# Transformer trunk: windowed and memory attention, Fourier mixing, squared-ReLU feed-forward network

A Trainium2 kernel in Tile, and a series of changes to it. Each change is traced through the code, then its result is given.

The kernel normalises and projects 256-row groups, computes a Fourier mixing branch, runs windowed and memory attention over pairs of 128-row blocks, and ends with a feed-forward network over three 768-row chunks. Most matrix products split each fp32 operand into a high and a low part and sum three matmuls in PSUM; transposes also run on the tensor engine. The feed-forward part walks steps `(c, j, q)`, with `presum` three steps and `presplit` two steps ahead of `product`, while `slices` of the previous `j` accumulate into `acc`. At the end of each chunk but the last a tail loop interleaves 24 slices with `build`, which prepares the next chunk's operands. Tile orders engines and DMAs by tile dependencies, and the `bufs` of each tag bound how far work runs ahead.

## The inputs

The reference program's inputs, by name, type and shape:

~~~text
x_prompt: float32 [1, 2048, 1024]
x_sample: float32 [1, 256, 1024]
mem_prompt: float32 [1, 256, 1024]
mem_sample: float32 [1, 256, 1024]
g_mix: float32 [1, 1024]
w_in: float32 [1, 1024, 1280]
g_mem: float32 [1, 1024]
w_mem_kv: float32 [1, 1024, 512]
sinks: float32 [1, 8]
g_grp: float32 [1, 1024]
w_out: float32 [1, 1024, 1024]
g_ffn: float32 [1, 1024]
w_ff1: float32 [1, 1024, 4096]
w_ff2: float32 [1, 4096, 1024]
g_final: float32 [1024]
~~~

## The kernel

This version passes the check below. Parts that the changes do not touch are left out, as marked.

~~~python
from contextlib import ExitStack
from itertools import chain
import numpy as np
import concourse.bass as bass
import concourse.tile as tile
from concourse import mybir
from concourse._compat import with_exitstack
F32 = mybir.dt.float32
F32R = mybir.dt.float32r
BF16 = mybir.dt.bfloat16
AF = mybir.ActivationFunctionType
ALU = mybir.AluOpType
AX = mybir.AxisListType
PSUM = bass.MemoryType.PSUM
DRAM = bass.MemoryType.DRAM
P = 128
D = 1024
KT = D // P
S0, S1 = 2048, 256
T = S0 + S1
NB0, NB1 = S0 // P, S1 // P
NBLK = NB0 + NB1
NH, NMH, HD = 8, 4, 64
NQ = NH + NMH
INW = 1280
FF = 4096
NF = FF // P
EPS = 1e-6
BIG = 1e30
CH = 768
NCH = T // CH
CT = CH // P
C1, C2, C3 = (float(np.cos(np.pi / 8)), float(np.sqrt(0.5)), float(np.sin(np.pi / 8)))
def _split(a):
    a = np.ascontiguousarray(a, dtype=np.float32)
    u = a.view(np.uint32).astype(np.uint64)
    u = (u + 0x7FF + ((u >> 12) & 1)) & 0xFFFFF000
    h = u.astype(np.uint32).view(np.float32)
    return h, (a - h).astype(np.float32)
def _tables():
    ident = np.eye(P, dtype=np.float32)
    a = np.arange(P)
    c = np.arange(3 * P)
    dist = np.abs(c[None, :] - P - a[:, None]).astype(np.float32)
    slopes = np.exp2(-np.arange(1, NH + 1, dtype=np.float32))
    bias = np.where(dist[:, None, :] <= P, slopes[None, :, None] * dist[:, None, :], np.float32(BIG))
    bias = np.ascontiguousarray(bias.astype(np.float32))
    ch = np.arange(HD)
# ... lines 49 to 56 left out
    seq = np.zeros((11, P, 2, P))
    s2 = np.arange(P)[:, None]
    t2 = np.arange(P)[None, :]
    for i in range(11):
        if i < 9:
            n, r, t1 = S0, 16, i
        else:
            n, r, t1 = S1, 2, i - 9
        ang = 2 * np.pi * ((s2 * (t1 + r * t2)) % n) / n
# ... lines 66 to 71 left out
def _channel_order():
    lo, mid, hi = [], [], []
    for m in range(2):
        for g in range(2):
            b = (2 * m + g) * HD
            lo += [b + d for d in range(1, 32)]
            hi += [b + HD - d for d in range(1, 32)]
        b = 2 * m * HD
        mid += [b, b + HD, b + 32, b + HD + 32]
    return np.array(lo + mid + hi)
@with_exitstack
def trunk(ctx, tc, x, mem, w_in, w_mem, w_out, w1, w2, g_mix, g_mem, g_grp, g_ffn,
          g_final, sinks, ident_d, bias_d, cdft_d, seq_d, y):
    nc = tc.nc
    pe, act, dve, pool, sp = nc.tensor, nc.scalar, nc.vector, nc.gpsimd, nc.sync
    def mm(out, lhsT, rhs, start, stop):
        pe.matmul(out, lhsT, rhs, start=start, stop=stop)
    def hi_of(out, src, scale=1.0):
        act.activation(out, src, AF.Copy, scale=scale)
    def lo_of(out, src, hi, eng=None):
        (eng or dve).tensor_tensor(out=out, in0=src, in1=hi.bitcast(F32), op=ALU.subtract)
    cpool = ctx.enter_context(tc.tile_pool(name="consts", bufs=1))
    dpool = ctx.enter_context(tc.tile_pool(name="scratch", bufs=1, space=DRAM))
    ident = cpool.tile([P, P], F32, name="ident")
    sp.dma_start(ident, ident_d)
    mhalf = cpool.tile([P, 4], F32, name="mhalf")
    dve.memset(mhalf, -0.5)
    Qd = dpool.tile([NBLK, P, NQ, P], F32R, name="Qd")
    Kd = dpool.tile([P, 2, 2, T], F32R, name="Kd")
    Vd = dpool.tile([NBLK, P, 2, 2, HD], F32R, name="Vd")
    Kmd = dpool.tile([2, P, NMH, 2, 2 * P], F32R, name="Kmd")
    Vmd = dpool.tile([2, P, 2, NMH, 2, HD], F32R, name="Vmd")
    Yd0 = dpool.tile([S0, 2 * P], F32, name="Yd0")
    Yd1 = dpool.tile([S1, 2 * P], F32, name="Yd1")
    X2d = dpool.tile([T, D], F32, name="X2d")
    def rstd_of(st, width):
        pool.tensor_scalar(out=st, in0=st, scalar1=1.0 / width, scalar2=EPS, op0=ALU.mult, op1=ALU.add)
        pool.tensor_tensor(out=st, in0=st, in1=mhalf[:, 0:st.shape[1]], op=ALU.pow)
    def region(stack, side, name, bufs=1, space=None):
        kw = {} if space is None else {"space": space}
        return stack.enter_context(tc.tile_pool(name=name, bufs=bufs, side=side, reuse_waits="tile", **kw))
    left, right = ExitStack(), ExitStack()
    if True:
# ... lines 115 to 119 left out
        cdft = apool.tile([P, 2, P], F32R, name="cdft")
        def stage4k(name):
            return apool.tile([P, D], F32, tag="x", bufs=4, name=name)
        def norm(xs, gbc, name):
            for i, xt in enumerate(xs):
                jk = apool.tile([P, D], BF16, tag="Ks", bufs=1, name=f"jk_{name}_{i}")
                st = apool.tile([P, 1], F32, tag="st", bufs=4, name=f"st_{name}_{i}")
                act.activation(jk, xt, AF.Square, accum_out=st)
                rstd_of(st, D)
                dve.scalar_tensor_tensor(out=xt, in0=xt, scalar=st, in1=gbc, op0=ALU.mult, op1=ALU.mult)
        def transposed(xs, name):
            hh, hl = [], []
            for kp in range(KT // 2):
                ps = pst.tile([P, 2, 2, P], F32, tag="t", name=f"tp_{name}_{kp}")
# ... lines 134 to 137 left out
                h = apool.tile([P, 2, 2, P], F32R, tag="hT", bufs=11, name=f"hh_{name}_{kp}")
                l = apool.tile([P, 2, 2, P], F32R, tag="hT", bufs=11, name=f"hl_{name}_{kp}")
# ... lines 140 to 145 left out
        def proj_T(ps, wh, wl, hh, hl):
            for k in range(KT):
                mm(ps, wh(k), hh[k], k == 0, False)
                mm(ps, wh(k), hl[k], False, False)
                mm(ps, wl(k), hh[k], False, k == KT - 1)
        def proj_N(ps, wh, wl, hh, hl, i):
            t = slice(i * P, (i + 1) * P)
            for k in range(KT):
                mm(ps, hh[k][:, t], wh(k), k == 0, False)
                mm(ps, hh[k][:, t], wl(k), False, False)
                mm(ps, hl[k][:, t], wh(k), False, k == KT - 1)
        def loads(src, name):
            xs = []
            for i in range(2):
                xt = stage4k(f"x_{name}_{i}")
                sp.dma_start(xt, src[i * P:(i + 1) * P, :])
                xs.append(xt)
            return xs
        def stage(i, name):
            if i % 2:
                return stage4k(name)
            return apool.tile([P, D], F32, tag="Qs", bufs=2, name=name)
        mem0 = loads(mem[0:256, :], "m0")
        gmem = fpool.tile([P, D], F32, tag="F8", bufs=5, name="gmem")
# ... lines 170 to 172 left out
        for kq in range(2):
            wm.append([fpool.tile([P, 4, 512], F32R, tag="F8", bufs=5, name=f"wm{c}_{kq}") for c in "hl"])
# ... lines 175 to 182 left out
        def wmem(c, lo, hi):
            return lambda k: wm[k // 4][c][:, k % 4, lo:hi]
        def mem_kv(r, hh, hl):
            for m in range(2):
                ps = psm.tile([P, 256], F32, tag="m", name=f"km_{r}_{m}")
                proj_T(ps, wmem(0, m * P, (m + 1) * P), wmem(1, m * P, (m + 1) * P), hh, hl)
                kt = fpool.tile([P, 2, 256], F32R, tag="Mh", bufs=2, name=f"kms_{r}_{m}")
# ... lines 190 to 195 left out
            for i in range(2):
                ps = psm.tile([P, 256], F32, tag="m", name=f"vm_{r}_{i}")
                proj_N(ps, wmem(0, 256, 512), wmem(1, 256, 512), hh, hl, i)
                vt = fpool.tile([P, NMH, 2, HD], F32R, tag="Ml", bufs=2, name=f"vms_{r}_{i}")
# ... lines 200 to 207 left out
        win = [[apool.tile([P, INW], F32R, name=f"win{c}_{k}") for c in "hl"] for k in range(KT)]
        gmix = apool.tile([P, D], F32, name="gmix")
        x0 = None
        for i in range(10):
            s = stage(i, f"wins_{i}")
# ... lines 213 to 215 left out
            if i < 8:
# ... lines 217 to 219 left out
                lo_of(wl[:, 0:D], s, wh[:, 0:D])
            else:
                k0 = (i - 8) * 4
                sv = s.rearrange("p (k n) -> p k n", k=4)
# ... lines 224 to 228 left out
        mem_kv(1, *mt1)
        pool.dma_start(cdft, cdft_d)
        def winc(c, lo, hi):
            return lambda k: win[k][c][:, lo:hi]
        def f8(name):
            return fpool.tile([P, 8, 2 * P], F32, tag="F8", bufs=5, name=name)
        TT = dve.tensor_tensor
        def add(o, a, b):
            TT(out=o, in0=a, in1=b, op=ALU.add)
        def sub(o, a, b):
            TT(out=o, in0=a, in1=b, op=ALU.subtract)
        X = f8("X")
        fe, fo, fab, ffg = f8("fe"), f8("fo"), f8("fab"), f8("ffg")
        def odd(j):
            sub(ffg[:, j - 1], fo[:, j], fo[:, 8 - j])
            add(ffg[:, j + 2], fo[:, j], fo[:, 8 - j])
        def quarter(j):
            add(fab[:, j:j + 2], fe[:, j:j + 2], fe[:, j + 4:j + 6])
            sub(fab[:, j + 4:j + 6], fe[:, j:j + 2], fe[:, j + 4:j + 6])
        X1 = fpool.tile([P, 2, 2 * P], F32, name="X1")
        ready = {}
        def fetch(g):
            if g < 9:
                ready[g] = x0 if g == 0 else loads(x[g * 256:(g + 1) * 256, :], f"x{g}")
        def channel_mix(g, u, xg):
            pg = psg.tile([P, 2, 2, P], F32, tag="g", name=f"pg_{g}")
            for i in range(2):
                for m in range(2):
                    t = slice(i * P, (i + 1) * P)
                    mm(pg[:, i, m], u[0][:, m, t], cdft[:, 0], True, False)
                    mm(pg[:, i, m], u[0][:, m, t], cdft[:, 1], False, False)
                    mm(pg[:, i, m], u[1][:, m, t], cdft[:, 0], False, True)
            dst = X[:, g * 2:g * 2 + 2] if g < 4 else xg
            act.activation(dst, pg.rearrange("p i m c -> p i (m c)"), AF.Copy)
            if 4 <= g < 8:
                js = slice(2 * (g - 4), 2 * (g - 4) + 2)
# ... lines 265 to 273 left out
        def values(g, vT):
            vt = apool.tile([P, 2, 2, 2, HD], F32R, tag="Vs", bufs=1, name=f"vs_{g}")
            pv = pst.tile([P, 2, P], F32, tag="t", name=f"pv_{g}")
            for i in range(2):
                pe.transpose(pv[:, i], vT[:, i * P:(i + 1) * P], ident)
            psv = pv.rearrange("p i (v d) -> p i v d", v=2)
            hi_of(vt[:, :, :, 0], psv)
            lo_of(vt[:, :, :, 1], psv, vt[:, :, :, 0])
            sp.dma_start(Vd[2 * g:2 * g + 2].rearrange("b p v l d -> p b (v l d)").bitcast(F32),
                         vt.rearrange("p b v l d -> p b (v l d)").bitcast(F32))
        def group(g, side=None):
            hh, hl = ready.pop(g)
            fetch(g + 1)
            cs = slice(g * 256, (g + 1) * 256)
            post = None
            for mp in (3, 2, 0, 1, 4):
                if mp == 1 and g < 8:
                    norm(ready[g + 1], gmix, f"x{g + 1}")
                if mp == 4 and g < 8:
                    ready[g + 1] = transposed(ready[g + 1], f"x{g + 1}")
                ps = psm.tile([P, 2, 256], F32, tag="m", name=f"pj_{g}_{mp}")
# ... lines 295 to 297 left out
                if post:
                    post()
                    post = None
                if mp == 3:
                    xg = None
                    if g >= 4:
                        xg = X1 if g == 8 else fpool.tile([P, 2, 2 * P], F32, tag="xg", bufs=1, name=f"xg_{g}")
                    u = [apool.tile([P, 2, 256], F32R, tag=f"u{c}", bufs=1, name=f"u{c}_{g}") for c in "hl"]
# ... lines 306 to 308 left out
                elif mp == 2:
                    vT = apool.tile([P, 256], F32, tag="vT", bufs=1, name=f"vT_{g}")
                    act.activation(vT, ps[:, 1], AF.Copy)
                    kt = apool.tile([P, 2, 256], F32R, tag="Ks", bufs=1, name=f"ks_{g}")
                    hi_of(kt[:, 0], ps[:, 0])
# ... lines 314 to 319 left out
                else:
                    q = apool.tile([P, 2, 2, 2, P], F32R, tag="Qs", bufs=2, name=f"q_{g}_{mp}")
                    qv = q.rearrange("p b j e t -> p e j b t")
                    pv = ps.rearrange("p j (b t) -> p j b t", b=2)
                    for e in range(2):
                        a = slice(e * HD, (e + 1) * HD)
                        o = slice((1 - e) * HD, (2 - e) * HD)
                        for j in range(2):
                            act.activation(qv[a, e, j], pv[a, j], AF.Copy, scale=-0.125)
                            dve.scalar_tensor_tensor(out=qv[o, e, j], in0=pv[a, j], scalar=-0.125,
                                                     in1=qv[a, e, j].bitcast(F32), op0=ALU.mult, op1=ALU.subtract)
# ... lines 331 to 338 left out
        ggf = fpool.tile([P, 256], F32, name="ggf")
        sp.dma_start(ggf, g_grp[512:768].partition_broadcast(P))
        def axpy(o, a, c, b, op):
            dve.scalar_tensor_tensor(out=o, in0=a, scalar=c, in1=b, op0=ALU.mult, op1=op)
        def spectrum(ti, M, full, nrev):
            seq = apool.tile([P, 2, 2, 2, P], F32R, tag="x", bufs=4, name=f"seq_{ti}")
            pool.dma_start(seq[:, 0:nrev], seq_d[ti, :, 0:nrev])
            n = 2 if full else 1
            Mh = fpool.tile([P, 2, 2, P], F32R, tag="Mh", bufs=2, name=f"Mh_{ti}")
            Ml = fpool.tile([P, 2, 2, P], F32R, tag="Ml", bufs=2, name=f"Ml_{ti}")
            hi_of(Mh[:, 0:n], M[:, 0:n])
            lo_of(Ml[:, 0:n], M[:, 0:n], Mh[:, 0:n])
            po = psg.tile([P, 2, 2, P], F32, tag="g", name=f"po_{ti}")
# ... lines 352 to 362 left out
        def spread(ti, po, nrev, outs):
            yr = fpool.tile([P, 2, 256], F32, tag="yr", bufs=2, name=f"yr_{ti}")
            qs = fpool.tile([P, 2, 2, 62], F32, tag="qs", bufs=1, name=f"qs_{ti}")
# ... lines 366 to 373 left out
            st = fpool.tile([P, 2], F32, tag="fst", bufs=2, name=f"fst_{ti}")
            for r in range(nrev):
                jk = fpool.tile([P, 256], BF16, tag="fjk", bufs=1, name=f"fjk_{ti}_{r}")
# ... lines 377 to 381 left out
        def fourier():
# ... lines 383 to 402 left out
            def cols(t):
                return t.rearrange("p (m c) -> p m c", m=2)
            YA, YB = f8("YA"), f8("YB")
            YS = fpool.tile([P, 2, 2 * P], F32, name="YS")
            def place(t1):
                if t1 > 8:
                    return [YS[:, t1 - 9]]
                rows = [t1, 16 - t1] if 0 < t1 < 8 else [t1]
                return [(YA if t < 8 else YB)[:, t % 8] for t in rows]
            A, B = slice(0, 66), slice(66, 128)
            def mtile(ti):
                return fpool.tile([P, 2, 2, P], F32, tag="M", bufs=2, name=f"M_{ti}")
            def comb(u, v, op):
                return lambda out, c, eng: eng.tensor_tensor(out=out, in0=cols(u)[:, :, c], in1=cols(v)[:, :, c], op=op)
            def lin(u, s, v, op):
                return lambda out, c, eng: axpy(out, cols(u)[:, :, c], s, cols(v)[:, :, c], op)
            def scal(u, s):
                return lambda out, c, eng: act.activation(out, cols(u)[:, :, c], AF.Copy, scale=s)
            PL, MI = ALU.add, ALU.subtract
            def pair(t1, re, ni_pos, ni_neg):
                M = mtile(t1)
                re(M[:, 0, :, A], A, dve)
                re(M[:, 1, :, B], B, pool)
                ni_pos(M[:, 0, :, B], B, pool)
                ni_neg(M[:, 1, :, A], A, dve)
                return M
            def real(ti, a0, a1, op):
                M = mtile(ti)
                TT(out=M[:, 0].rearrange("p m c -> p (m c)"), in0=a0, in1=a1, op=op)
                return M
# ... lines 433 to 445 left out
            ]
            waiting = None
            act.activation(cv, cv, AF.Copy, scale=C2)
            for ti, build in plan:
                M = build()
                full = 0 < ti < 8
                po = spectrum(ti, M, full, 2 if full else 1)
                if waiting:
                    spread(*waiting)
                waiting = (ti, po, 2 if full else 1, place(ti))
                if ti == 10:
                    spread(*waiting)
# ... lines 458 to 474 left out
    if True:
# ... lines 476 to 481 left out
        bias = ip.tile([P, NH, 3 * P], BF16, name="bias")
        pool.dma_start(bias, bias_d)
        nsink = ip.tile([P, NH], F32, name="nsink")
        sp.dma_start(nsink, sinks.partition_broadcast(P))
        dve.tensor_scalar(out=nsink, in0=nsink, scalar1=-1.0, scalar2=0.0, op0=ALU.mult, op1=ALU.add)
        def load_pair(b0):
# ... lines 488 to 492 left out
            kk = ip.tile([P, 2, 2, 4 * P], F32R, tag="kk", bufs=2, name=f"kb_{b0}")
            sp.dma_start(kk[:, :, :, 0:nk * P].bitcast(F32), Kd[:, :, :, ka * P:kz * P].bitcast(F32))
            vv = ip.tile([P, 4, 2, 2, HD], F32R, tag="vv", bufs=2, name=f"vb_{b0}")
            pair = []
            for b in (b0, b0 + 1):
                q = ip.tile([P, NQ, P], F32R, tag="q", bufs=3, name=f"qb_{b}")
# ... lines 499 to 504 left out
                stt = ip.tile([P, 40], F32, tag="stats", bufs=4, name=f"stats_{b}")
# ... lines 506 to 508 left out
        def load_mem(r):
            km = ip.tile([P, NMH, 2, 2 * P], F32R, tag="km", bufs=1, name=f"km_{r}")
            sp.dma_start(km.bitcast(F32), Kmd[r].bitcast(F32))
            vm = ip.tile([P, 2, NMH, 2, HD], F32R, tag="vm", bufs=1, name=f"vm_{r}")
            sp.dma_start(vm.bitcast(F32), Vmd[r].bitcast(F32))
            memkv[r] = (km, vm)
        def ptile(name):
            return ip.tile([P, 512], F32, tag="p", bufs=4, name=name)
        def a_win(B, u):
            b, st, n, c0 = B["b"], B["st"], B["nk"] * P, B["c0"]
            s = ps_s.tile([P, 3 * P], F32, tag="s", name=f"s_{b}_{u}")
# ... lines 520 to 523 left out
            dve.tensor_tensor_reduce(out=p[:, 0:n], in0=s[:, 0:n], in1=bias[:, u, c0:c0 + n],
                                     scale=1.0, scalar=nsink[:, u:u + 1], op0=ALU.add, op1=ALU.min,
                                     accum_out=st[:, u:u + 1])
            act.activation(p[:, 0:n], p[:, 0:n], AF.Exp, bias=st[:, u:u + 1], scale=-1.0,
                           accum_out=st[:, 12 + u:13 + u])
            return p
        def a_mem(pair, h):
            b0 = pair[0]["b"]
            km, _ = memkv[pair[0]["r"]]
            s = ps_s.tile([P, 2, 256], F32, tag="s", name=f"sm_{b0}_{h}")
            p = ptile(f"pm_{b0}_{h}")
            for i, B in enumerate(pair):
                for l in range(2):
                    mm(s[:, i], B["q"][:, NH + h], km[:, h, l], l == 0, l == 1)
            for i, B in enumerate(pair):
                st, o = B["st"], NH + h
                dve.tensor_reduce(out=st[:, o:o + 1], in_=s[:, i], axis=AX.X, op=ALU.min)
                act.activation(p[:, i * 256:(i + 1) * 256], s[:, i], AF.Exp, bias=st[:, o:o + 1], scale=-1.0,
                               accum_out=st[:, 12 + o:13 + o])
            return p
        def b_win(B, u, p):
            b, nk = B["b"], B["nk"]
            t = ps_t.tile([P, 4, P], F32, tag="t", name=f"t_{b}_{u}")
            for j in range(nk):
                pe.transpose(t[:, j], p[:, j * P:(j + 1) * P], ident)
            if u % 4 == 0:
                B["pt", u // 4] = [bp.tile([P, 3, 4, P], F32R, tag=f"pt{c}", bufs=2, name=f"pt{c}_{b}_{u}") for c in "hl"]
            h, l = (x[:, 0:nk, u % 4] for x in B["pt", u // 4])
            hi_of(h, t[:, 0:nk])
            lo_of(l, t[:, 0:nk], h)
        def b_mem(pair, h, p):
            b0 = pair[0]["b"]
            t = ps_t.tile([P, 2, 2, P], F32, tag="t", name=f"tm_{b0}_{h}")
            for j in range(2):
                for i in range(2):
                    pe.transpose(t[:, j, i], p[:, i * 256 + j * P:i * 256 + (j + 1) * P], ident)
            mh = bp.tile([P, 2, 256], F32R, tag="pmh", bufs=2, name=f"pmh_{b0}_{h}")
            ml = bp.tile([P, 2, 256], F32R, tag="pml", bufs=2, name=f"pml_{b0}_{h}")
            tv = t.rearrange("p j i t -> p j (i t)")
            hi_of(mh, tv)
            lo_of(ml, tv, mh)
            return mh, ml
        def evac_o(po, name):
            ot = bp.tile([P, 4, P], F32, tag="ot", bufs=2, name=name)
            act.activation(ot, po, AF.Copy)
            return ot
        def combine(B, heads, srcs, name):
            st, yt = B["st"], B["y"]
            po = ps_o.tile([P, 4, 2, HD], F32, tag="o", name=name)
            for i, src in enumerate(srcs):
                pe.transpose(po[:, i].rearrange("p l d -> p (l d)"), src, ident)
            ol = bp.tile([P, 4, HD], F32, tag="ol", bufs=2, name=f"l{name}")
            act.activation(ol, po[:, :, 1], AF.Copy)
            c0 = heads * HD if heads < NH else 768
            ys = yt[:, c0:c0 + 256].rearrange("p (h d) -> p h d", d=HD)
            TT(out=ol, in0=po[:, :, 0], in1=ol, op=ALU.add)
            TT(out=ys, in0=ol, in1=st[:, 12 + heads:16 + heads].unsqueeze(2).to_broadcast([P, 4, HD]), op=ALU.mult)
        def recip(B, a, n):
            st = B["st"]
            dve.reciprocal(out=st[:, 12 + a:12 + a + n], in_=st[:, 12 + a:12 + a + n])
        def c_win(B, kv):
            b, st = B["b"], B["st"]
            h, l = B.pop(("pt", kv))
            po = ps_o.tile([P, 4, P], F32, tag="o", name=f"ot_{b}_{kv}")
# ... lines 588 to 596 left out
            sub(st[:, es], st[:, hs], nsink[:, hs])
            act.activation(st[:, es], st[:, es], AF.Exp)
            add(st[:, 12 + 4 * kv:16 + 4 * kv], st[:, 12 + 4 * kv:16 + 4 * kv], st[:, es])
            recip(B, 4 * kv, 4)
# ... lines 601 to 603 left out
        def ytile(B):
            if "y" in B:
                return
            b = B["b"]
            B["y"] = bp.tile([P, D], F32, tag="y", bufs=3, name=f"y_{b}")
        def yload(B):
            b = B["b"]
            src = Yd1[(b - NB0) * P:(b - NB0 + 1) * P] if B["r"] else Yd0[b * P:(b + 1) * P]
            sp.dma_start(B["y"][:, 512:768], src)
        def c_mem(pair, h, mh, ml):
            b0 = pair[0]["b"]
            vm = memkv[pair[0]["r"]][1]
            if h % 2 == 0:
                pair[0]["mo"] = ps_o.tile([P, 2, 256], F32, tag="o", name=f"otm_{b0}_{h}")
# ... lines 618 to 624 left out
            if h < 3:
                return None
            ots = pair[0]["ot"]
            def fin():
                for i, B in enumerate(pair):
                    ytile(B)
                    recip(B, NH, NMH)
                    combine(B, NH, [ots[g // 2][:, (g % 2) * 2 + i] for g in range(4)], f"om_{B['b']}")
                    normalise(B, 768, 256, 25)
            return fin
        def normalise(B, c0, w, si):
            b, st = B["b"], B["st"]
            ys = B["y"][:, c0:c0 + w]
            jk = bp.tile([P, 512], BF16, tag="ol", bufs=2, name=f"jk_{b}_{si}")
            act.activation(jk[:, 0:w], ys, AF.Square, accum_out=st[:, si:si + 1])
            rstd_of(st[:, si:si + 1], w)
            dve.scalar_tensor_tensor(out=ys, in0=ys, scalar=st[:, si:si + 1], in1=wctx["g"][:, c0:c0 + w],
                                     op0=ALU.mult, op1=ALU.mult)
        def stage_e(B):
            b = B["b"]
            B["yT"] = []
            for g in range(2):
                t = ps_t.tile([P, 4, P], F32, tag="t", name=f"ty_{b}_{g}")
                for j in range(4):
                    pe.transpose(t[:, j], B["y"][:, (4 * g + j) * P:(4 * g + j + 1) * P], ident)
                h = bp.tile([P, 4, P], F32R, tag="yth", bufs=3, name=f"yth_{b}_{g}")
                l = bp.tile([P, 4, P], F32R, tag="ytl", bufs=3, name=f"ytl_{b}_{g}")
                hi_of(h, t)
                lo_of(l, t, h)
                B["yT"].append((h, l))
        wo = []
        wctx = {}
        def open_out():
            wctx["g"] = bp.tile([P, D], F32, name="ggrp")
            sp.dma_start(wctx["g"], g_grp.partition_broadcast(P))
            for k in range(KT):
                wh = bp.tile([P, D], F32R, name=f"woh_{k}")
                wl = bp.tile([P, D], F32R, name=f"wol_{k}")
                s = bp.tile([P, D], F32, tag="xr", bufs=2, name=f"wos_{k}")
                sp.dma_start(s, w_out[k * P:(k + 1) * P, :])
                hi_of(wh, s)
                lo_of(wl, s, wh, pool if k % 2 else dve)
                wo.append((wh, wl))
        def outproj(B):
            b = B["b"]
            xt = bp.tile([P, D], F32, tag="xr", bufs=2, name=f"xr_{b}")
            sp.dma_start(xt, x[b * P:(b + 1) * P, :])
            for n in range(2):
                ps = ps_p.tile([P, 512], F32, tag="p", name=f"op_{b}_{n}")
# ... lines 674 to 686 left out
        def drain(n):
            while n > 0 and feed:
                try:
                    next(feed[0])
                    n -= 1
                except StopIteration:
                    feed.pop(0)
# ... lines 694 to 698 left out
        NU = 2 * NH + NMH
# ... lines 700 to 702 left out
        LA, LB = 2, 3
        def at(n, f):
            later.setdefault(n, []).append(f)
        def done(B):
            normalise(B, 0, 512, 24)
        def start_out(B):
            stage_e(B)
            feed.append(outproj(B))
        n = 0
        while n < len(units) + LB or later:
            if n < len(units):
                kind, b0, i, h = units[n]
                if n % NU == (10 if n < NU else 2) and b0 + 2 < NBLK:
                    pairs[b0 + 2] = load_pair(b0 + 2)
                if kind == "m" and b0 == NB0 and h == 0:
                    load_mem(1)
                pend_a[n] = a_win(pairs[b0][i], h) if kind == "w" else a_mem(pairs[b0], h)
            m = n - LA
            if 0 <= m < len(units):
                kind, b0, i, h = units[m]
                if kind == "w":
                    b_win(pairs[b0][i], h, pend_a.pop(m))
                else:
                    pend_b[m] = b_mem(pairs[b0], h, pend_a.pop(m))
            m = n - LB
            if 0 <= m < len(units):
                kind, b0, i, h = units[m]
                if kind == "w" and h % 4 == 3:
                    B = pairs[b0][i]
# ... lines 732 to 752 left out
    if True:
        lp = region(left, "left", "ffn_l")
        rp = region(right, "right", "ffn_r")
        ps_h = region(right, "right", "ps_fh", 1, PSUM)
        ps_t = region(left, "left", "ps_ft", 2, PSUM)
        ps_y = region(left, "left", "ps_fy", 2, PSUM)
        HC = CH // 2
        NJ = NF // 2
        KH = KT // 2
        gffnT = lp.tile([P, KT], F32, name="gffnT")
        sp.dma_start(gffnT, g_ffn)
        gfin = rp.tile([P, D], F32, name="gfin")
        sp.dma_start(gfin, g_final.partition_broadcast(P))
        def granule(name, src):
            t = lp.tile([P, 512], F32, tag="raw", bufs=10, name=name)
            if src is not None:
                sp.dma_start(t, src)
            return t
        def sums(name):
            return lp.tile([P, 5 * P], F32, tag="sum", bufs=3, name=name)
        def norm_load(c, i):
            r0 = c * CH + i * P
            return [granule(f"xs{n}_{c}_{i}", X2d[r0:r0 + P, n * 512:(n + 1) * 512]) for n in range(2)]
        def norm_tile(xs, c, i):
            st = rp.tile([P, 2], F32, tag="fst", bufs=4, name=f"fs_{c}_{i}")
            for n in range(2):
                jk = rp.tile([P, 512], BF16, tag="fjk", bufs=1, name=f"fj{n}_{c}_{i}")
                act.activation(jk, xs[n], AF.Square, accum_out=st[:, n:n + 1])
            pool.tensor_tensor(out=st[:, 0:1], in0=st[:, 0:1], in1=st[:, 1:2], op=ALU.add)
            rstd_of(st[:, 0:1], D)
            for n in range(2):
                act.activation(xs[n], xs[n], AF.Copy, scale=st[:, 0:1])
        def build(XT, c):
            q1, q2 = [], []
            def push(unit):
# ... lines 788 to 792 left out
                if q1:
                    i, k, R = q1.pop(0)
                    S = sums(f"S_{c}_{i}_{k}").rearrange("p (o t) -> p o t", o=5)
                    pool.tensor_tensor(out=S[:, 0], in0=R[:, 2], in1=R[:, 3], op=ALU.add)
                    pool.tensor_tensor(out=S[:, 1], in0=R[:, 0], in1=R[:, 3], op=ALU.subtract)
                    pool.tensor_tensor(out=S[:, 2], in0=R[:, 1], in1=R[:, 2], op=ALU.subtract)
                    pool.tensor_tensor(out=S[:, 3:5], in0=R[:, 0:2], in1=R[:, 2:4], op=ALU.add)
                    h, l = (x[:, :, k, i * P:(i + 1) * P] for x in XT)
                    hi_of(h[:, 0:2], R[:, 2:4])
                    lo_of(l[:, 0:2], R[:, 2:4], h[:, 0:2])
                    q2.append((i, k, S))
                if unit:
                    i, k, xa, xb = unit
                    t = ps_t.tile([P, 4, P], F32, tag="t", name=f"tf_{c}_{i}_{k}")
                    ks = slice(k * P, (k + 1) * P)
                    for o, xx in enumerate((xb[0], xa[1], xa[0], xb[1])):
                        pe.transpose(t[:, o], xx[:, ks], ident)
                    R = granule(f"R_{c}_{i}_{k}", None).rearrange("p (o t) -> p o t", o=4)
                    for o in range(2):
                        act.activation(R[:, o::2], t[:, o::2], AF.Copy, scale=gffnT[:, o * KH + k:o * KH + k + 1])
                    q1.append((i, k, R))
            H2 = CT // 2
# ... lines 815 to 818 left out
            for i in range(H2):
# ... lines 820 to 822 left out
                for k in range(KH):
                    push((i, k, xl[i], xl[i + H2]))
                    if i + 1 < H2 and k in (1, 2):
                        o = i + 1 + (k - 1) * H2
                        norm_tile(xl[o], c, o)
                    yield
            push(None)
            yield
            push(None)
        def make_xt(c):
            XT = [lp.tile([P, 7, KH, HC], F32R, name=f"XT{q}_{c}", tag=f"XT{q}", bufs=1) for q in "hl"]
            return XT, build(XT, c)
        PROD = {1: ((0, 3, ALU.add), 2), 2: ((2, 3, ALU.add), 0), 3: ((0,), 3), 4: ((3,), 4),
                5: ((0, 1, ALU.add), 1), 6: ((2, 0, ALU.subtract), 5), 7: ((1, 3, ALU.subtract), 6)}
        ORDER = (1, 4, 5, 2, 3, 7, 6)
        steps = [(c, j, q) for c in range(NCH) for j in range(NJ) for q in ORDER]
        raw, summed, ops, w2t = {}, {}, {}, {}
        def w1_load(c, j):
            for a in (0, 3, 1, 2):
                raw[c, j, a] = granule(f"w1_{c}_{j}_{a}", w1[j, a])
        def w2_load(c, j):
            raw[c, j, "w2"] = [[granule(f"w2_{c}_{j}_{n}_{q}", w2[2 * j + q, :, n * 512:(n + 1) * 512])
                                for q in range(2)] for n in range(2)]
        def w2_split(c, j, n):
            out = []
            for q in range(2):
                s = raw[c, j, "w2"][n][q]
                h = rp.tile([P, 512], F32R, tag="w2h", bufs=6, name=f"w2h_{c}_{j}_{n}_{q}")
                l = rp.tile([P, 512], F32R, tag="w2l", bufs=6, name=f"w2l_{c}_{j}_{n}_{q}")
                hi_of(h, s)
                lo_of(l, s, h, pool)
                out.append((h, l))
            w2t[c, j, n] = out
        def presum(s):
            if s >= len(steps):
                return
            c, j, q = steps[s]
            if (c, j, 0) not in raw:
                w1_load(c, j)
            a = PROD[q][0]
            if len(a) == 1:
                summed[s] = raw[c, j, a[0]]
                return
            t = sums(f"as_{c}_{j}_{q}")[:, 0:512]
            pool.tensor_tensor(out=t, in0=raw[c, j, a[0]], in1=raw[c, j, a[1]], op=a[2])
            summed[s] = t
        def presplit(s):
            if s >= len(steps):
                return
            c, j, q = steps[s]
            t = summed.pop(s)
            h = rp.tile([P, KH, P], F32R, tag="w1h", bufs=3, name=f"w1h_{c}_{j}_{q}")
            l = rp.tile([P, KH, P], F32R, tag="w1l", bufs=3, name=f"w1l_{c}_{j}_{q}")
            tv = t.rearrange("p (k m) -> p k m", k=KH)
            hi_of(h, tv)
            lo_of(l, tv, h)
            ops[s] = (h, l)
        H = {}
        def quarter(c, j, nm, r):
            dve.scalar_tensor_tensor(out=r, in0=r, scalar=0.0, in1=r, op0=ALU.max, op1=ALU.mult)
            def split():
                h = rp.tile([P, HC], F32R, tag="hh", bufs=6, name=f"hh_{c}_{j}_{nm}")
                l = rp.tile([P, HC], F32R, tag="hl", bufs=6, name=f"hl_{c}_{j}_{nm}")
                hi_of(h, r)
                lo_of(l, r, h)
                H[c, j, nm] = (h, l)
            return split
        def product(s, XT):
            c, j, q = steps[s]
            bi = PROD[q][1]
            h, l = ops.pop(s)
            ps = ps_h.tile([P, HC], F32, tag="h", bufs=4, name=f"pr_{c}_{j}_{q}")
            for k in range(KH):
                mm(ps, h[:, k], XT[0][:, bi, k], k == 0, False)
                mm(ps, h[:, k], XT[1][:, bi, k], False, False)
                mm(ps, l[:, k], XT[0][:, bi, k], False, k == KH - 1)
            return ps
        def post(s, ps, M):
            c, j, q = steps[s]
            def mt(i):
                M[i] = rp.tile([P, HC], F32, tag="m", bufs=7, name=f"m{i}_{c}_{j}")
                return M[i]
            def ptt(o, a, b, op):
                pool.tensor_tensor(out=o, in0=a, in1=b, op=op)
            if q in (1, 4, 5):
                act.activation(mt(q), ps, AF.Copy)
                if q == 5:
                    ptt(mt("d"), M[4], M[5], ALU.subtract)
# ... lines 911 to 919 left out
            elif q == 7:
                add(M[1], M[1], ps)
                return [quarter(c, j, 0, M[1])]
            else:
                add(M["x"], M["x"], ps)
                return [quarter(c, j, 3, M["x"])]
            return []
        def slices(c, j, acc, byrow=False):
            order = [(n, i) for n in range(2) for i in range(CT)]
            if byrow:
                order.sort(key=lambda o: o[1])
            for n, i in order:
                ns = slice(n * 512, (n + 1) * 512)
                half, o = divmod(i, CT // 2)
                ts_ = slice(o * P, (o + 1) * P)
                ps = ps_y.tile([P, 512], F32, tag="y", name=f"y_{c}_{j}_{i}_{n}")
                for q in range(2):
                    hh, hl = H[c, j, 2 * q + half]
                    wh, wl = w2t[c, j, n][q]
                    mm(ps, hh[:, ts_], wh, q == 0, False)
                    mm(ps, hh[:, ts_], wl, False, False)
                    mm(ps, hl[:, ts_], wh, False, q == 1)
                add(acc[i][:, ns], acc[i][:, ns], ps)
                yield n, i
        def final(c, at, i):
            r0 = c * CH + i * P
            st = rp.tile([P, 2], F32, tag="fst", bufs=4, name=f"ff_{c}_{i}")
            for n in range(2):
                jk = rp.tile([P, 512], BF16, tag="fjk", bufs=1, name=f"fk{n}_{c}_{i}")
                act.activation(jk, at[:, n * 512:(n + 1) * 512], AF.Square, accum_out=st[:, n:n + 1])
            pool.tensor_tensor(out=st[:, 0:1], in0=st[:, 0:1], in1=st[:, 1:2], op=ALU.add)
            rstd_of(st[:, 0:1], D)
            dve.scalar_tensor_tensor(out=at, in0=at, scalar=st[:, 0:1], in1=gfin, op0=ALU.mult, op1=ALU.mult)
            act.dma_start(y[r0:r0 + P, :], at)
        XT, g = make_xt(0)
        for _ in g:
            pass
        for s in range(3):
            presum(s)
        for s in range(2):
            presplit(s)
        s = 0
        deferred = []
        finals = []
        acc = None
        for c in range(NCH):
            prev = None
            for j in range(NJ):
                B = {}
                tail = j == NJ - 1 and c + 1 < NCH
                for qi in range(7):
                    if not tail or qi < 4:
                        presum(s + 3)
                    if not tail or qi < 5:
                        presplit(s + 2)
                    if qi == 1:
                        w2_load(c, j)
                    ps = product(s, XT)
                    if not (tail and qi == 6):
                        for f in deferred:
                            f()
                        deferred = []
                    deferred += post(s, ps, B)
                    if qi == 3:
                        w2_split(c, j, 0)
                    if qi == 6 and not tail:
                        w2_split(c, j, 1)
                    if finals:
                        finals.pop(0)()
                    if j == 0 and qi == 6:
                        acc = [rp.tile([P, D], F32, tag="acc", bufs=6, name=f"acc_{c}_{i}") for i in range(CT)]
                        for i in range(CT):
                            r0 = c * CH + i * P
                            sp.dma_start(acc[i], X2d[r0:r0 + P, :])
                    if prev is not None and qi > 0 and not tail:
                        for _ in range(2):
                            next(prev)
                    s += 1
                if tail:
                    XTn, g = make_xt(c + 1)
                    turn = 0
                    for m, (n, i) in enumerate(chain(prev, slices(c, j, acc))):
                        while turn * 24 < (m + 1) * 15:
                            next(g, None)
                            turn += 1
                            if turn == 11:
                                for o in range(3):
                                    presum(s + o)
                        if m == 5:
                            w2_split(c, j, 1)
                        if m == 9:
                            for f in deferred:
                                f()
                            deferred = []
                    for _ in g:
                        pass
                    for o in range(2):
                        presplit(s + o)
                    XT = XTn
                    finals = [lambda c=c, a=acc[i], i=i: final(c, a, i) for i in range(CT)]
                else:
                    prev = slices(c, j, acc)
            if c + 1 == NCH:
                for f in deferred:
                    f()
                for n, i in slices(c, j, acc, True):
                    if n == 1:
                        final(c, acc[i], i)
        right.close()
        left.close()
def kernel(**inputs):
    import concourse.bacc as _bacc
    from concourse.bass_utils import run_bass_kernel_spmd as _run
    v = {n: np.asarray(a) for n, a in inputs.items()}
    order = _channel_order()
# ... lines 1035 to 1057 left out
    for name, a in feeds:
        a = np.ascontiguousarray(a)
        arrays[f"in_{name}_dram"] = a
        args.append(nc.dram_tensor(f"in_{name}_dram", a.shape, mybir.dt.from_np(a.dtype), kind="ExternalInput").ap())
    out = nc.dram_tensor("out_0_dram", (T, D), F32, kind="ExternalOutput").ap()
    with tile.TileContext(nc) as tc:
        trunk(tc, *args, out)
    r = _run(nc, [arrays], core_ids=[0])
    got = np.asarray(r.results[0]["out_0_dram"])
    return got[:S0].reshape(1, S0, D), got[S0:].reshape(1, S1, D)
~~~

## The check

Each version is built for the chip and then run in the instruction-level simulator with its race detector on. The run must end, and the outputs must be finite and agree with the reference within bounds. A version can fail by a data race (a PSUM bank conflict among them), a semaphore race, a deadlock, NaN or inf, wrong values, a read of memory that it has not written, or a refusal by the build. The simulator fills memory that was never written with NaN and refuses most reads of bytes that still belong to an earlier tile. Tile gives a tile its slot at its first write; tiles of one tag take their slots in the order in which the code first writes them, while other ready work may be reordered; a deadlock over slots is found when the kernel is built.

## Change 1, to the kernel above

This one passes the check and is taken as given; a later change starts from it.

~~~diff
--- before.py
+++ after.py
@@ -951,6 +951,8 @@
             rstd_of(st[:, 0:1], D)
             dve.scalar_tensor_tensor(out=at, in0=at, scalar=st[:, 0:1], in1=gfin, op0=ALU.mult, op1=ALU.mult)
             act.dma_start(y[r0:r0 + P, :], at)
+        EVEN = (0, 2, 2, 2, 2, 2, 2)
+        TAIL = (0, 0, 0, 0, 0, 0, 0)
         XT, g = make_xt(0)
         for _ in g:
             pass
@@ -991,23 +993,23 @@
                         for i in range(CT):
                             r0 = c * CH + i * P
                             sp.dma_start(acc[i], X2d[r0:r0 + P, :])
-                    if prev is not None and qi > 0 and not tail:
-                        for _ in range(2):
+                    if prev is not None:
+                        for _ in range((TAIL if tail else EVEN)[qi]):
                             next(prev)
                     s += 1
                 if tail:
                     XTn, g = make_xt(c + 1)
                     turn = 0
                     for m, (n, i) in enumerate(chain(prev, slices(c, j, acc))):
-                        while turn * 24 < (m + 1) * 15:
+                        while turn * (24 - sum(TAIL)) < (m + 1) * 15:
                             next(g, None)
                             turn += 1
                             if turn == 11:
                                 for o in range(3):
                                     presum(s + o)
-                        if m == 5:
+                        if m == 5 - sum(TAIL) or m == 0 and sum(TAIL) >= 6:
                             w2_split(c, j, 1)
-                        if m == 9:
+                        if m == 9 - sum(TAIL):
                             for f in deferred:
                                 f()
                             deferred = []
~~~

## Change 2, to the kernel above

~~~diff
--- before.py
+++ after.py
@@ -857,7 +857,7 @@
             if s >= len(steps):
                 return
             c, j, q = steps[s]
-            if (c, j, 0) not in raw:
+            if q == ORDER[0]:
                 w1_load(c, j)
             a = PROD[q][0]
             if len(a) == 1:
@@ -968,10 +968,8 @@
                 B = {}
                 tail = j == NJ - 1 and c + 1 < NCH
                 for qi in range(7):
-                    if not tail or qi < 4:
-                        presum(s + 3)
-                    if not tail or qi < 5:
-                        presplit(s + 2)
+                    presum(s + 3)
+                    presplit(s + 2)
                     if qi == 1:
                         w2_load(c, j)
                     ps = product(s, XT)
~~~

This change makes `presum` call `w1_load` whenever `q == ORDER[0]` and runs `presum(s + 3)` and `presplit(s + 2)` at every `qi`, tails included, while the tail loop keeps its own calls. Two things are to be checked: whether `summed` and `ops` hold valid entries for each step when `presplit` and `product` pop them, and whether tags `raw`, `sum` and `w1h`/`w1l` have slots for all tiles written around the tail.

In a tail, `s + 3` at `qi` 4, 5 and 6 names the next chunk's first three steps, and `presplit(s + 2)` at `qi` 5 and 6 pops the first two. At `turn == 11` `presum` runs on the same three; `q == ORDER[0]` repeats `w1_load`, so `raw` names a second set with equal data and `summed` is refilled. The closing `presplit` calls refill `ops` for two steps, and the third waits in `summed` for `qi == 0`. Every pop finds a valid entry.

The first set's readers all stand at `qi` 4 to 6: operands (0, 3), (3,) and (0, 1); granule 2 has none. They need slots freed by chunk c's products, nothing from `build`, so the four `raw` slots return. The replaced `sum` tile and the two replaced `w1h`/`w1l` pairs have no later reader and return too.

The second set comes at turn 11, when `build` has reached `i == 2`. Rows 0, 1, 3 and 4 are then transposed; four granules of rows 2 and 5 plus four of `w1` make 8 of 10, leaving two for `R`. The tail has its slots.

Verdict: it passes the check.

Result: the version passed the check.

## Change 3, on top of change 1

~~~diff
--- before.py
+++ after.py
@@ -1007,9 +1007,9 @@
                             if turn == 11:
                                 for o in range(3):
                                     presum(s + o)
-                        if m == 5 - sum(TAIL) or m == 0 and sum(TAIL) >= 6:
+                        if m == 5:
                             w2_split(c, j, 1)
-                        if m == 9 - sum(TAIL):
+                        if m == 9:
                             for f in deferred:
                                 f()
                             deferred = []
@@ -1062,7 +1062,7 @@
         arrays[f"in_{name}_dram"] = a
         args.append(nc.dram_tensor(f"in_{name}_dram", a.shape, mybir.dt.from_np(a.dtype), kind="ExternalInput").ap())
     out = nc.dram_tensor("out_0_dram", (T, D), F32, kind="ExternalOutput").ap()
-    with tile.TileContext(nc) as tc:
+    with tile.TileContext(nc, schedule_with_timeline_sim=True) as tc:
         trunk(tc, *args, out)
     r = _run(nc, [arrays], core_ids=[0])
     got = np.asarray(r.results[0]["out_0_dram"])
~~~

This change writes the tail loop's two trigger points as the constants 5 and 9 and passes `schedule_with_timeline_sim=True` to `tile.TileContext`. Two things are to be checked: whether `w2_split(c, j, 1)` and `deferred` still run before the slices that read `w2t` and `H`, and whether the order chosen under the new flag leaves every waiting tile, such as `q` with `bufs=3`, a slot that gets released.

The version it starts from triggers at `m == 5 - sum(TAIL) or m == 0 and sum(TAIL) >= 6` and at `m == 9 - sum(TAIL)`. `TAIL` holds seven zeros, so these already mean 5 and 9. A tail draws nothing from `prev` beforehand, hence m = 0 to 11 are the previous `j`'s slices. This `j` reads `H` from m = 12 and `w2t[c, j, 1]` from m = 18; both triggers come first.

Within one pool, and without `offset=`, only tiles of one tag compete for a slot, and their first writes keep the code's order under any scheduling. A ready instruction therefore stays ready whichever is taken before it, and a deadlock needs a circle in the waits themselves. Those waits are the ones of the version it starts from, which passes.

For `q`, the current pair's two tiles and the next pair's first fill three slots. The fourth waits for reads by the current pair's units, such as `B["q"][:, NH + h]`. Those units use their own pair's `q`, and their `s` and `p` tiles stand ahead of the next pair's in those tags. Nothing they need waits for the fourth `q`, so its slot is released, and Tile's semaphores hold the DMA until then.

Verdict: it passes the check.

Result: the version passed the check.

## Change 4, to the kernel above

~~~diff
--- before.py
+++ after.py
@@ -847,8 +847,8 @@
             out = []
             for q in range(2):
                 s = raw[c, j, "w2"][n][q]
-                h = rp.tile([P, 512], F32R, tag="w2h", bufs=6, name=f"w2h_{c}_{j}_{n}_{q}")
-                l = rp.tile([P, 512], F32R, tag="w2l", bufs=6, name=f"w2l_{c}_{j}_{n}_{q}")
+                h = rp.tile([P, 512], F32R, tag="w2h", bufs=5, name=f"w2h_{c}_{j}_{n}_{q}")
+                l = rp.tile([P, 512], F32R, tag="w2l", bufs=5, name=f"w2l_{c}_{j}_{n}_{q}")
                 hi_of(h, s)
                 lo_of(l, s, h, pool)
                 out.append((h, l))
~~~

This change lowers `bufs` from 6 to 5 for the tags `w2h` and `w2l` in `w2_split`. Two things are to be checked: whether the tiles of `w2_split(c, j, 0)` can get slots while `prev` still has to read the previous `j`'s four tiles, and whether the `raw` granules that `w2_split` reads are released in time for the tail's loads, with no circular wait.

When `w2_split(c, j, 0)` runs at `qi == 3`, the previous `j` owns four tiles of each tag, so one of five slots is free. The second new tile waits for the six `n == 0` slices of `prev`. Four of these were drawn at `qi` 1 and 2, and two follow at `qi == 3`; in a tail all six are m = 0 to 5. They read the old `w2t` and the old `H`, use `ps_y` and add into `acc`, so none waits for the new tile and they may go ahead of it. `w2_split(c, j, 1)` then meets two old `n == 1` tiles and two new ones; its second tile waits for the remaining `prev` slices, which again read old tiles only.

In a tail the `raw` granules of `w2` stay until their splits read them. Those splits wait on `prev` slices alone, and these touch no `raw` granule, no `R` and no `XT`. `build`, which queues for `raw` behind them, therefore waits on work that never waits on `build`. Every wait points back to the previous `j`, so no circle closes.

Verdict: it passes the check.

Result: the version passed the check.

## Change 5, to the kernel above

~~~diff
--- before.py
+++ after.py
@@ -857,7 +857,7 @@
             if s >= len(steps):
                 return
             c, j, q = steps[s]
-            if (c, j, 0) not in raw:
+            if q == ORDER[0]:
                 w1_load(c, j)
             a = PROD[q][0]
             if len(a) == 1:
@@ -879,7 +879,8 @@
             ops[s] = (h, l)
         H = {}
         def quarter(c, j, nm, r):
-            dve.scalar_tensor_tensor(out=r, in0=r, scalar=0.0, in1=r, op0=ALU.max, op1=ALU.mult)
+            act.activation(r, r, AF.Relu)
+            pool.tensor_tensor(out=r, in0=r, in1=r, op=ALU.mult)
             def split():
                 h = rp.tile([P, HC], F32R, tag="hh", bufs=6, name=f"hh_{c}_{j}_{nm}")
                 l = rp.tile([P, HC], F32R, tag="hl", bufs=6, name=f"hl_{c}_{j}_{nm}")
~~~

This change makes `presum` call `w1_load` when `q == ORDER[0]`, and replaces the fused instruction in `quarter` by a Relu on `act` and a multiply on `pool`. Two things are to be checked: whether `presum` meets `ORDER[0]` exactly once per `(c, j)`, before any other step reads `raw`, and whether every `r` given to `quarter` lies where `pool` can access it and holds the squared Relu when `split` reads it.

The prologue runs `presum` on steps 0 to 2. Outside a tail each iteration adds step `s + 3`; in a tail the guard `qi < 4` stops at the chunk's last step, and `turn == 11` adds the next chunk's first three, after which `qi == 0` continues with `s + 3`. Each step is met once and in order. `ORDER[0]` opens every group of seven, so `w1_load` fills `raw[c, j, a]` once per `(c, j)`, ahead of the six other steps.

The printed calls pass `M[1]` and `M["x"]`, and `mt` makes its tiles in `rp`, opened without `space` and so in SBUF. The replaced line took `r` as both tensor inputs of a VectorE instruction; the Trainium skill's PSUM page says that a second PSUM input there is read as zeros, so its squares require `r` in SBUF, which `pool` can access.

`max(r, 0) * r` equals Relu(r) squared. The Relu on `act`, the product on `pool` and the reads by `hi_of` and `lo_of` in `split` all name the same tile in that order, so Tile's dependencies make each wait for the one before.

Verdict: it passes the check.

Result: the version passed the check.

## Change 6, on top of change 2

~~~diff
--- before.py
+++ after.py
@@ -1,5 +1,4 @@
 from contextlib import ExitStack
-from itertools import chain
 import numpy as np
 import concourse.bass as bass
 import concourse.tile as tile
@@ -847,8 +846,8 @@
             out = []
             for q in range(2):
                 s = raw[c, j, "w2"][n][q]
-                h = rp.tile([P, 512], F32R, tag="w2h", bufs=6, name=f"w2h_{c}_{j}_{n}_{q}")
-                l = rp.tile([P, 512], F32R, tag="w2l", bufs=6, name=f"w2l_{c}_{j}_{n}_{q}")
+                h = rp.tile([P, 512], F32R, tag="w2h", bufs=5, name=f"w2h_{c}_{j}_{n}_{q}")
+                l = rp.tile([P, 512], F32R, tag="w2l", bufs=5, name=f"w2l_{c}_{j}_{n}_{q}")
                 hi_of(h, s)
                 lo_of(l, s, h, pool)
                 out.append((h, l))
@@ -857,7 +856,7 @@
             if s >= len(steps):
                 return
             c, j, q = steps[s]
-            if q == ORDER[0]:
+            if (c, j, 0) not in raw:
                 w1_load(c, j)
             a = PROD[q][0]
             if len(a) == 1:
@@ -995,24 +994,17 @@
                     s += 1
                 if tail:
                     XTn, g = make_xt(c + 1)
-                    turn = 0
-                    for m, (n, i) in enumerate(chain(prev, slices(c, j, acc))):
-                        while turn * 24 < (m + 1) * 15:
-                            next(g, None)
-                            turn += 1
-                            if turn == 11:
-                                for o in range(3):
-                                    presum(s + o)
-                        if m == 5:
-                            w2_split(c, j, 1)
-                        if m == 9:
+                    for n, i in prev:
+                        next(g, None)
+                        if n == 1 and i == 4:
                             for f in deferred:
                                 f()
                             deferred = []
+                            w2_split(c, j, 1)
+                    for n, i in slices(c, j, acc):
+                        next(g, None)
                     for _ in g:
                         pass
-                    for o in range(2):
-                        presplit(s + o)
                     XT = XTn
                     finals = [lambda c=c, a=acc[i], i=i: final(c, a, i) for i in range(CT)]
                 else:
~~~

This change lowers `w2h`/`w2l` to five slots, restores the `raw` lookup in `presum`, and replaces the tail's chained loop by two loops without `presum` or `presplit`. Two things are to be checked: whether the ten `raw` slots suffice for `build` while the next chunk's `w1` granules are held, and whether five `w2h`/`w2l` slots let both `w2_split` calls proceed before the slices that read them.

At `qi == 4` of a tail `presum(s + 3)` loads the next chunk's four `w1` granules. With `(c, j, 0) not in raw` this is their only set, and `presum` for q = 2, 7 and 6 reads all four in chunk c + 1. `build` loads two granules per row tile; its `k` loop has no load, so rows 0, 3, 1 and 4, used there by `push` and `norm_tile`, are loaded before its first `push`. 4 + 8 = 12 granules meet 10 slots: row 4 gets none.

Every `R` queues behind row 4 in tag `raw`. Without `R` the two `t` tiles of k = 0 and 1 are never read, so k = 2 has no `t` slot of two. Rows 0 and 3 keep four slots until k = 3, and row 1 keeps two until `i == 1`. The `w1` granules cannot go first: the `sum` tile of q = 2 stands behind `build`'s `S` tiles, which read `R`. The circle is closed.

For `w2h`/`w2l`, the last of five slots comes from `prev` slices that read old tiles only, so both splits could proceed. The deadlock lies in `raw`.

Verdict: it deadlocks.

Result: the version deadlocked.

~~~text
DeadlockException: Deadlock detected!
Tile acc_1_0_15118 (needed by I-15124, InstDMACopy from kernel.py::990) is waiting for a slot of tag 'acc' of pool 'ffn_r' (bufs=6); all of that tag's slots are held by acc_0_0_10068, acc_0_1_10069, acc_0_2_10070, acc_0_3_10071, acc_0_4_10072, acc_0_5_10073.
Tile tf_1_0_2_14487 (needed by I-14488, InstMatmult from kernel.py::808) is waiting for a slot of tag 't' of pool 'ps_ft' (bufs=2); all of that tag's slots are held by tf_1_0_0_14429, tf_1_0_1_14452.
Tile xs0_1_4_14425 (needed by I-14426, InstDMACopy from kernel.py::768) is waiting for a slot of tag 'raw' of pool 'ffn_l' (bufs=10); all of that tag's slots are held by w1_1_0_0_14289, w1_1_0_1_14293, w1_1_0_2_14295, w1_1_0_3_14291, xs0_1_0_14377, xs0_1_1_14421, xs0_1_3_14381, xs1_1_0_14379, xs1_1_1_14423, xs1_1_3_14383.
[cut]
~~~

## Change 7, to the kernel above

~~~diff
--- before.py
+++ after.py
@@ -951,6 +951,8 @@
             rstd_of(st[:, 0:1], D)
             dve.scalar_tensor_tensor(out=at, in0=at, scalar=st[:, 0:1], in1=gfin, op0=ALU.mult, op1=ALU.mult)
             act.dma_start(y[r0:r0 + P, :], at)
+        EVEN = (0, 2, 2, 2, 2, 2, 2)
+        TAIL = (0, 0, 0, 0, 0, 0, 0)
         XT, g = make_xt(0)
         for _ in g:
             pass
@@ -1060,7 +1062,7 @@
         arrays[f"in_{name}_dram"] = a
         args.append(nc.dram_tensor(f"in_{name}_dram", a.shape, mybir.dt.from_np(a.dtype), kind="ExternalInput").ap())
     out = nc.dram_tensor("out_0_dram", (T, D), F32, kind="ExternalOutput").ap()
-    with tile.TileContext(nc) as tc:
+    with tile.TileContext(nc, schedule_with_timeline_sim=True) as tc:
         trunk(tc, *args, out)
     r = _run(nc, [arrays], core_ids=[0])
     got = np.asarray(r.results[0]["out_0_dram"])
~~~

This change defines the tables `EVEN` and `TAIL`, which no printed line reads, and passes `schedule_with_timeline_sim=True` to `tile.TileContext`. Two things are to be checked: whether the order chosen under the new flag lets `load_pair` obtain a released slot for each `q` tile with `bufs=3`, and whether it does the same for the `raw`, `sum` and `w2h`/`w2l` tiles around the tail loop.

`q` has three slots: the current pair holds two, and `load_pair` adds two. The fourth tile waits for reads by the current pair's units, such as `B["q"][:, NH + h]`. These units need only their own pair's `q`, and their `s` and `p` tiles precede the next pair's in those tags. First writes within a tag keep the code's order, so a ready instruction stays ready whatever the flag takes first, and this wait always ends.

Around the tail the guard `qi < 4` keeps the next `w1` out of `raw`. `build`'s first eight granules and two unsplit `w2` granules make ten; `R` waits for `w2_split(c, j, 1)`. That split needs two `w2h`/`w2l` slots: four old and two new tiles fill six, and slices m = 0 to 5, which read old tiles only, free two.

At `turn == 11` `presum` takes two of three `sum` slots, for q = 1 and q = 5, leaving one for `S`. Their `presplit` calls, with the one for q = 4, use three `w1h`/`w1l` slots and wait for no `S`. No wait leads back to itself in any order.

Verdict: it passes the check.

Result: the version passed the check.
